# Fused multi-branch mixer block with modulated RMS norm, mLSTM, pooling and gating

A Trainium2 kernel in Tile, and a series of changes to it. Each change is traced through the code, then its result is given.

The kernel streams weight panels from DRAM: `Stream.load` brings a quarter panel into `wraw`, and `step` splits it into a rounded `hi` part on ScalarE and a remainder `lo` on VectorE. TensorE forms fp32-like products from three terms, `hi` by `hi`, `hi` by `lo` and `lo` by `hi`, into one of eight PSUM banks, and an evacuation function copies or activates the result. The opening phase computes the modulation, the RMS statistics and the first two `q` panels from unnormalised input, then corrects those rows and builds the normalised activations `self.h`. Further work runs as generators in `self.side`, which `tick` advances once per unit of a panel. Row-sized tiles share one tag with 33 slots; the scheduler derives the waits for data from each tile's writes and reads.

## The inputs

The reference program's inputs, by name, type and shape:

~~~text
x_prompt: float32 [1, 1024, 1024]
x_sample: float32 [8, 8, 1024]
c_prompt: float32 [1, 1024]
c_sample: float32 [8, 1024]
state_mlstm_C: float32 [1, 8, 4, 256, 256]
state_mlstm_n: float32 [1, 8, 4, 256]
state_mlstm_m: float32 [1, 8, 4]
state_pool: float32 [1, 8, 15, 1024]
w_mod: float32 [1, 1024, 3072]
b_mod: float32 [1, 3072]
norm_g: float32 [1, 1024]
w_in: float32 [1, 1024, 13320]
b_if: float32 [1, 8]
sgu_ln_g: float32 [1, 1024]
sgu_ln_b: float32 [1, 1024]
w_sgu: float32 [1, 4, 128, 128]
b_sgu: float32 [1, 4, 128]
mlstm_norm_g: float32 [1, 1024]
w_pool: float32 [1, 4, 256, 256]
pool_scale: float32 [1, 1024]
w_br_a: float32 [1, 1024, 1024]
w_br_b: float32 [1, 1024, 1024]
w_br_c: float32 [1, 1024, 1024]
w_out: float32 [1, 1024, 1024]
final_norm_g: float32 [1024]
~~~

## The kernel

This version passes the check below. Parts that the changes do not touch are left out, as marked.

~~~python
import numpy as np
import concourse.bacc as bacc
import concourse.bass as bass
import concourse.tile as tile
from concourse import mybir
from concourse.bass_utils import run_bass_kernel_spmd
F32 = mybir.dt.float32
F32R = mybir.dt.float32r
AF = mybir.ActivationFunctionType
ALU = mybir.AluOpType
PSUM = bass.MemoryType.PSUM
DRAM = bass.MemoryType.DRAM
D = 1024
TP = 1024
NB = 8
TS = 64
T = TP + TS
NH = 4
KT = 8
EPS = 1e-6
NEG = -1e30
GROUPS = ((0, 364), (364, 362), (726, 362))
WINDOWS = (2, 4, 8, 16)
PB = 15
SW = 1088
QK = 2
NQ = KT // QK
PW = 264
class Stream:
    def __init__(self, kb):
        self.kb = kb
        self.queue = []
        self.loads = []
        self.nload = 0
        self.nprep = 0
        self.ahead = 4
    def add(self, src, cols=256):
        p = dict(src=src, cols=cols, hi=None, lo=None, done=0)
        self.queue.append(p)
        for q in range(NQ):
            self.loads.append([p, q, None])
        return p
    def load(self):
        if self.nload >= len(self.loads):
            return
        ent = self.loads[self.nload]
        p, q, _ = ent
        t = self.kb.wraw.tile([128, QK, PW], F32, tag="raw", name=f"raw{self.nload}")
        self.kb.nc.sync.dma_start(t[:, :, : p["cols"]], p["src"][:, q * QK : (q + 1) * QK, :])
        ent[2] = t
        self.nload += 1
    def step(self, between=None):
        if self.nprep >= len(self.loads):
            return
        while self.nload < min(self.nprep + self.ahead, len(self.loads)):
            self.load()
        p, q, t = self.loads[self.nprep]
        kb = self.kb
        n = p["cols"]
        if p["hi"] is None:
            p["hi"] = kb.wsp.tile([128, KT, PW], F32R, tag="whi", name=f"whi{self.nprep}")
            p["lo"] = kb.wsp.tile([128, KT, PW], F32R, tag="wlo", name=f"wlo{self.nprep}")
        sl = slice(q * QK, (q + 1) * QK)
        hi = p["hi"][:, sl, :n]
        kb.A.copy(hi, t[:, :, :n])
        if between is not None:
            between()
        kb.V.tensor_tensor(out=p["lo"][:, sl, :n], in0=t[:, :, :n], in1=hi.bitcast(F32), op=ALU.subtract)
        p["done"] += 1
        self.loads[self.nprep][2] = None
        self.nprep += 1
        while self.nload < min(self.nprep + self.ahead, len(self.loads)):
            self.load()
    def need(self, p):
        while p["done"] < NQ:
            self.step()
    def ahead_of(self, p):
        i = self.queue.index(p) + 1
        return i < len(self.queue) and self.queue[i]["done"] < NQ
class Builder:
    def __init__(self, tc, ins, outs):
# ... lines 82 to 89 left out
        self.S = tc.nc.sync
        self.side = []
        self.uid = 0
    def nm(self, s):
        self.uid += 1
        return f"{s}_{self.uid}"
    def slot(self, shape, dt=F32, name="s"):
        n = int(np.prod(shape[1:]))
        assert n <= SW, shape
        t = self.slots.tile([128, SW], dt, tag="s", name=self.nm(name))
        v = t[: shape[0], :n]
        if len(shape) == 3:
            v = v.rearrange("p (a b) -> p a b", b=shape[2])
        elif len(shape) == 4:
            v = v.rearrange("p (a b c) -> p a b c", b=shape[2], c=shape[3])
        return v
    def ps(self):
        return self.psum.tile([128, 512], F32, tag="ps", name=self.nm("ps"))
    def const(self, shape, name, dt=F32):
        return self.consts.tile(shape, dt, name=name)
    def cload(self, key, shape=None, src=None):
        src = self.i[key] if src is None else src
        t = self.const(list(shape or src.shape), "c_" + key)
        self.S.dma_start(t, src)
        return t
    def split(self, src, hi, lo):
        self.A.copy(hi, src)
        self.V.tensor_tensor(out=lo, in0=src, in1=hi.bitcast(F32), op=ALU.subtract)
    def rsqrt(self, y, x, t):
        self.rsqrt_start(y, x)
        self.rsqrt_end(y, x, t)
    def rsqrt_start(self, y, x):
        p, n = x.shape
        self.G.tensor_tensor(out=y, in0=x, in1=self.mhalf[:p, :n], op=ALU.pow)
    def rsqrt_end(self, y, x, t):
        self.V.scalar_tensor_tensor(out=t, in0=y, scalar=-0.5, in1=x, op0=ALU.mult, op1=ALU.mult)
        self.V.tensor_tensor(out=t, in0=t, in1=y, op=ALU.mult)
        self.V.scalar_tensor_tensor(out=y, in0=t, scalar=1.5, in1=y, op0=ALU.add, op1=ALU.mult)
    def tick(self, n=1):
        for _ in range(n):
            while self.side:
                try:
                    next(self.side[0])
                    break
                except StopIteration:
                    self.side.pop(0)
            else:
                return
    def drain(self):
        while self.side:
            self.tick()
    def prep_some(self, panel, u, total):
        want = -(-NQ * (u + 2) // max(1, total - 1))
        nxt = self.st.queue.index(panel) + 1
        if nxt < len(self.st.queue):
            p = self.st.queue[nxt]
            while p["done"] < min(NQ, want):
                self.st.step()
    def b_panel(self, panel, acts, evac, nk=KT, kouter=False, hook=None):
        self.st.need(panel)
        hi, lo = panel["hi"], panel["lo"]
        units = [(f, g) for f in range(2) for g in range(3)]
        def mms(ps, f, g, k):
            g0, n = GROUPS[g]
            ah, al = acts[k]
            fs = slice(f * 128, f * 128 + 128)
            trip = ((hi, ah), (hi, al), (lo, ah))
            for j, (w, a) in enumerate(trip):
                self.PE.matmul(ps[:, :n], w[:, k, fs], a[:, g0 : g0 + n],
                               start=(k == 0 and j == 0), stop=(k == nk - 1 and j == 2))
        if kouter:
            pss = [self.ps() for _ in units]
            for k in range(nk):
                if hook is not None:
                    hook(k)
                for (f, g), p in zip(units, pss):
                    mms(p, f, g, k)
                self.prep_some(panel, k, nk)
            for (f, g), p in zip(units, pss):
                evac(f, g, p[:, : GROUPS[g][1]])
            return
        for u, (f, g) in enumerate(units):
            p = self.ps()
            for k in range(nk):
                mms(p, f, g, k)
            evac(f, g, p[:, : GROUPS[g][1]])
            self.prep_some(panel, u, len(units))
            self.tick()
    def a_panel(self, panel, acts, stack, evac, cols=256):
        self.st.need(panel)
        hi, lo = panel["hi"], panel["lo"]
        for t in range(9):
# ... lines 182 to 190 left out
            else:
# ... lines 192 to 195 left out
                r = self.tmp.tile([64, PW], F32, tag="smp", name=self.nm("smp"), bufs=2)
                self.A.copy(r[:, :cols], p[64:128, :cols])
                self.V.tensor_tensor(out=r[:, :cols], in0=r[:, :cols], in1=p[0:64, :cols], op=ALU.add)
                evac(t, r[:, :cols])
            self.prep_some(panel, t, 9)
            self.tick()
    def build(self):
        tc = self.tc
        with (
            tc.tile_pool(name="consts", bufs=1) as self.consts,
            tc.tile_pool(name="wraw", bufs=5) as self.wraw,
            tc.tile_pool(name="wsp", bufs=2) as self.wsp,
            tc.tile_pool(name="tmp", bufs=3) as self.tmp,
            tc.tile_pool(name="slots", bufs=33) as self.slots,
            tc.tile_pool(name="psum", bufs=8, space=PSUM) as self.psum,
            tc.tile_pool(name="dram", bufs=1, space=DRAM) as self.dram,
# ... lines 212 to 214 left out
    def dtile(self, shape, name):
        return self.dram.tile(shape, F32, name=name)
    def body(self):
        i = self.i
        self.st = st = Stream(self)
        pan = {}
        order = (["q"], ["va"], ["k"], ["v"], ["zb"], ["ob"])
        for (nm_,) in order:
            for n in range(4):
                g = nm_ == "zb" and n == 0
                src = i["w_zb0"] if g else i["w_in"][self.PANEL[nm_] + n]
                pan[nm_, n] = st.add(src, 264 if g else 256)
        for n in range(4):
            for nm_ in ("p", "zc"):
                pan[nm_, n] = st.add(i["w_in"][self.PANEL[nm_] + n])
        for n in range(4):
            for nm_ in ("u", "za"):
                pan[nm_, n] = st.add(i["w_in"][self.PANEL[nm_] + n])
        for n in range(12):
            pan["mg", n] = st.add(i["w_in"][self.PANEL["mg"] + n])
        for x in (2, 0, 1):
            for n in range(4):
                pan["br", x, n] = st.add(i["w_br"][x * 4 + n])
        for n in range(4):
            pan["out", n] = st.add(i["w_out"][n])
        self.pan = pan
        self.qd = self.dtile([8, 128, T], "qd")
        self.kd = self.dtile([8, 128, T], "kd")
        self.vd = self.dtile([T, D], "vd")
# ... lines 244 to 257 left out
    def start(self):
# ... lines 259 to 261 left out
        def ssload(k):
            if k < KT:
                raws[k] = [self.slot([128, 4, 256], name="ss") for _ in range(2)]
                for j in range(2):
                    S.dma_start(raws[k][j], i["w_ms"][k, j])
        def xload():
            k = len(xs)
            x = self.slot([128, T], name="x")
            S.dma_start(x, i["xT"][k])
            xs.append(x)
        ssload(0)
        sel = self.cload("sel")
# ... lines 274 to 276 left out
        for what in self.ORDER_DMA:
# ... lines 278 to 282 left out
            else:
                self.st.load()
        self.ident = self.cload("ident")
        zero = self.zero = self.const([128, 64], "zero")
# ... lines 287 to 290 left out
        G.memset(ones, 1.0)
        self.scs = self.slot([128, KT, 64], F32R, name="scs")
        V.tensor_copy(self.scs, zero.unsqueeze(1).to_broadcast([128, KT, 64]))
        sc = self.const([128, KT, 9], "sc")
        A.activation(sc, cT, AF.Tanh, scale=0.5)
        V.scalar_tensor_tensor(out=sc, in0=sc, scalar=1.0, in1=cT, op0=ALU.add, op1=ALU.mult)
        V.tensor_scalar(sc, sc, 0.5, None, ALU.mult)
        A.copy(self.scs[:, :, 0:9], sc)
        V.tensor_tensor(out=self.scs[:, :, 32:41], in0=sc, in1=self.scs[:, :, 0:9].bitcast(F32), op=ALU.subtract)
        am = self.const([128, KT, 9], "am")
        sm = self.const([128, KT, 9], "sm")
        xsp, xas = [], {}
        sqs = []
        smp = slice(TP, T)
        bview = lambda ap: ap.rearrange("p (b j) -> p b j", j=8)
        bcol = lambda ap: ap.unsqueeze(2).to_broadcast([128, 8, 8])
        wsp, pmod = {}, {}
        def split_mod(k):
            wsp[k] = []
            for j in range(2):
                hi = self.slot([128, 4, 256], F32R, name="ssh")
                lo = self.slot([128, 4, 256], F32R, name="ssl")
                self.split(raws[k][j], hi, lo)
                wsp[k].append((hi, lo))
            raws.pop(k)
        def mul_mod(k):
            p = pmod[k] = self.ps()
            w = wsp.pop(k)
            for kk in range(KT):
                for j in range(2):
                    PE.matmul(p[:64, :256], self.scs[:, kk, :], w[kk // 4][j][:, kk % 4, :],
                              start=(kk == 0 and j == 0), stop=(kk == KT - 1 and j == 1))
        def copy_mod(k):
            t = self.tmp.tile([64, PW], F32, tag="smp", name=self.nm("smp"), bufs=2)
            A.copy(t[:, :256], pmod[k][:64, :256])
            pmod[k] = t
        def turn_mod(k):
            t = pmod.pop(k)
            p = self.ps()
            for j in range(2):
                PE.matmul(p[:, j * 16 : j * 16 + 9], t[:, j * 128 : j * 128 + 128], sel, start=True, stop=True)
            V.tensor_scalar(sm[:, k, :], p[:, 0:9], bmod[:, 0, k : k + 1], None, ALU.add)
            V.tensor_scalar(am[:, k, :], p[:, 16:25], bmod[:, 1, k : k + 1], ng[:, k : k + 1], ALU.add, ALU.mult)
        def scale_x(k):
            x = xs[k]
            xa = xas[k] = self.slot([128, T], name="xa")
            V.tensor_scalar(xa[:, :TP], x[:, :TP], am[:, k, 0:1], None, ALU.mult)
            V.tensor_tensor(out=bview(xa[:, smp]), in0=bview(x[:, smp]), in1=bcol(am[:, k, 1:9]), op=ALU.mult)
            hi = self.slot([128, T], F32R, name="xhi")
            lo = self.slot([128, T], F32R, name="xlo")
            xsp.append((hi, lo))
            A.copy(hi, xa)
        def low_x(k):
            V.tensor_tensor(out=xsp[k][1], in0=xas[k], in1=xsp[k][0].bitcast(F32), op=ALU.subtract)
        def square(k):
            x = xs[k]
            xs[k] = None
            sq = self.slot([128, T], name="sq") if k else None
            if k == 0:
                sqs.append(self.slot([128, T], name="acc"))
                A.activation(sqs[0], x, AF.Square)
            else:
                A.activation(sq, x, AF.Square)
                G.tensor_tensor(out=sqs[0], in0=sqs[0], in1=sq, op=ALU.add)
        rs = self.const([128, 9], "rs")
        rb = self.slot([128, T], name="rb")
        def rms_sum():
            p = self.ps()
            for t in range(9):
                m = 128 if t < 8 else 64
                PE.matmul(p[:m, t : t + 1], sqs[0][:, t * 128 : t * 128 + m], ones, start=True, stop=True)
            ms = self.const([128, 9], "ms")
            rt = self.const([128, 9], "rt")
            V.memset(ms, 1.0)
            V.tensor_scalar(ms[:, :8], p[:, :8], 1.0 / D, EPS, ALU.mult, ALU.add)
            V.tensor_scalar(ms[:64, 8:9], p[:64, 8:9], 1.0 / D, EPS, ALU.mult, ALU.add)
            self.rsqrt(rs, ms, rt)
        def rms_rows():
            for b in range(3):
                p = self.ps()
                n = 0
                for t in range(4 * b, min(9, 4 * b + 4)):
                    m = 128 if t < 8 else 64
                    PE.matmul(p[:, n : n + m], rs[:m, t : t + 1].to_broadcast([m, 128]), self.ident[:m, :m],
                              start=True, stop=True)
                    n += m
                A.copy(rb[:, b * 512 : b * 512 + n], p[:, :n])
        def mms(w, sums, k):
            ah, al = xsp[k]
            for part in (0, 1):
                for u in range(6):
                    f, (g0, n) = u // 3, GROUPS[u % 3]
                    fs = slice(f * 128, f * 128 + 128)
                    for j, (ww, a) in enumerate(((1, al),) if part else ((1, ah), (0, ah))):
                        PE.matmul(sums[u][:, :n], w["hi" if ww else "lo"][:, k, fs], a[:, g0 : g0 + n],
                                  start=(k == 0 and part == 0 and j == 0), stop=(k == KT - 1 and part == 1))
        self.h = []
        self.hs = self.slot([128, KT, 128], F32R, name="hstack")
        def h_scale(k):
            if k < KT:
                x = xas[k]
                (V, G)[k % 2].tensor_tensor(out=x, in0=x, in1=rb, op=ALU.mult)
        def make_h(k):
            if k >= KT:
                return
            x = xas.pop(k)
            V.tensor_tensor(out=bview(x[:, smp]), in0=bview(x[:, smp]), in1=bcol(sm[:, k, 1:9]), op=ALU.add)
            hh = self.slot([128, T], F32R, name="hhi")
            hl = self.slot([128, T], F32R, name="hlo")
            A.activation(hh[:, :TP], x[:, :TP], AF.Identity, bias=sm[:, k, 0:1])
            A.copy(hh[:, smp], x[:, smp])
            h_scale(k + 2)
            V.scalar_tensor_tensor(out=hl[:, :TP], in0=x[:, :TP], scalar=sm[:, k, 0:1], in1=hh[:, :TP].bitcast(F32),
                                   op0=ALU.add, op1=ALU.subtract)
            V.tensor_tensor(out=hl[:, smp], in0=x[:, smp], in1=hh[:, smp].bitcast(F32), op=ALU.subtract)
            A.copy(self.hs[:, k, 0:64], hh[:, smp].bitcast(F32))
            G.tensor_copy(self.hs[:, k, 64:128], hl[:, smp].bitcast(F32))
            self.h.append((hh, hl))
        def shift_mm(w):
            p = self.ps()
            for k in range(KT):
                for j in ("hi", "lo"):
                    PE.matmul(p[:64, :256], self.scs2[:, k, :], w[j][:, k, :256],
                              start=(k == 0 and j == "hi"), stop=(k == KT - 1 and j == "lo"))
            t = self.tmp.tile([64, PW], F32, tag="smp", name=self.nm("smp"), bufs=2)
            A.copy(t[:, :256], p[:64, :256])
            return t
        def shift_turn(t):
            p = self.ps()
            for j in range(2):
                PE.matmul(p[:, j * 16 : j * 16 + 9], t[:, j * 128 : j * 128 + 128], sel, start=True, stop=True)
            sw = self.tmp.tile([128, 2, 9], F32, tag="sw", name=self.nm("sw"), bufs=2)
            V.tensor_copy(sw, p[:, 0:32].rearrange("p (f x) -> p f x", x=16)[:, :, 0:9])
            return sw
        def raw_rows(sums):
            rows = [self.slot([128, T], name="row") for _ in range(2)]
            for u in range(6):
                f, (g0, n) = u // 3, GROUPS[u % 3]
                if u % 2:
                    V.tensor_copy(rows[f][:, g0 : g0 + n], sums[u][:, :n])
                else:
                    A.copy(rows[f][:, g0 : g0 + n], sums[u][:, :n])
            return rows
        def finish_rows(n, rows, sw):
            for f in range(2):
                G.tensor_tensor(out=rows[f], in0=rows[f], in1=rb, op=ALU.mult)
            yield
            for f in range(2):
                r = rows[f]
                A.activation(r[:, :TP], r[:, :TP], AF.Identity, bias=sw[:, f, 0:1])
                V.tensor_tensor(out=bview(r[:, smp]), in0=bview(r[:, smp]), in1=bcol(sw[:, f, 1:9]), op=ALU.add)
                G.dma_start(self.qd[2 * n + f], r)
                yield
        w0, w1 = self.pan["q", 0], self.pan["q", 1]
        sums = [self.ps() for _ in range(6)]
        seq = self.ORDER_PE
        nxt = {"m": 0, "x": 0}
        todo = list(seq)
        ready = []
        def prepare():
            if not todo:
                return
            what = todo.pop(0)
            k = nxt[what]
            nxt[what] += 1
            if what == "m":
                split_mod(k)
            else:
                scale_x(k)
            ready.append((what, k))
        prepare()
        prepare()
        V.tensor_scalar(bmod[:, 1, :], bmod[:, 1, :], 1.0, None, ALU.add)
        turned = 0
        lows = []
        def low():
            k = len(lows)
            if k < len(xsp):
                low_x(k)
                lows.append(k)
        while ready:
            what, k = ready.pop(0)
            if what == "m":
                mul_mod(k)
                copy_mod(k)
                if k:
                    turn_mod(k - 1)
                    turned = k
                prepare()
                if k == KT - 2:
                    self.st.step()
            else:
                if k == 0:
                    low()
                if turned == KT - 1:
                    turn_mod(KT - 1)
                    turned = KT
                if k < KT - 1:
                    self.st.step(prepare)
                low()
                square(k)
                mms(w0, sums, k)
        self.scs2 = self.slot([128, KT, 64], F32R, name="scs2")
        V.tensor_copy(self.scs2, zero.unsqueeze(1).to_broadcast([128, KT, 64]))
        A.copy(self.scs2[:, :, 0:9], sm)
        V.tensor_tensor(out=self.scs2[:, :, 32:41], in0=sm, in1=self.scs2[:, :, 0:9].bitcast(F32), op=ALU.subtract)
        rows = raw_rows(sums)
        sums = [self.ps() for _ in range(6)]
        sw = []
        nh = 0
        for k in range(KT):
            mms(w1, sums, k)
            xsp[k] = None
            if k == 0:
                t = shift_mm(w0)
            if k == 1:
                sw.append(shift_turn(t))
                rms_sum()
            if k == 2:
                rms_rows()
                h_scale(0)
                h_scale(1)
            if 2 < k < 7:
                make_h(nh)
                make_h(nh + 1)
                nh += 2
            if k > 3:
                self.st.step()
        t = shift_mm(w1)
        rows2 = raw_rows(sums)
        sw.append(shift_turn(t))
        self.side = [finish_rows(0, rows, sw[0]), finish_rows(1, rows2, sw[1]), self.gen_gate()]
        self.b_panel(self.pan["q", 2], self.h, self.evac_rows(2, self.qd))
    def evac_rows(self, n, dst, scale=None):
        st = {}
        def evac(f, g, ps):
            g0, w = GROUPS[g]
            if g == 0:
                st[f] = self.slot([128, T], name="row")
            if scale is None:
                self.A.copy(st[f][:, g0 : g0 + w], ps)
            else:
                self.A.mul(st[f][:, g0 : g0 + w], ps, scale)
            if g == 2:
                self.G.dma_start(dst[2 * n + f], st.pop(f))
        return evac
    def gen_gate(self):
        i, V, S, PE = self.i, self.V, self.S, self.PE
        row = self.slot([9, D], name="gate")
        bm = self.slot([9, D], name="bgate")
        S.dma_start(bm, i["bmodg"].partition_broadcast(9))
        def load(n):
            if n == 4:
                return None
            w = []
            for j in range(2):
                raw = self.slot([128, 4, 256], name="wg")
                S.dma_start(raw, i["w_mg"][n][:, j * 4 : j * 4 + 4, :])
                w.append([raw, None, None])
            return w
        nxt = load(0)
        yield
        for n in range(4):
            w = nxt
            for j in range(2):
                w[j][1:] = [self.slot([128, 4, 256], F32R, name="wgs") for _ in range(2)]
                self.split(*w[j])
            nxt = load(n + 1)
            yield
            p = self.ps()
            for k in range(KT):
                for j in (1, 2):
                    PE.matmul(p[:64, :256], self.scs[:, k, :], w[k // 4][j][:, k % 4, :],
                              start=(k == 0 and j == 1), stop=(k == KT - 1 and j == 2))
            r = row[:, n * 256 : n * 256 + 256]
            self.A.copy(r, p[32:41, :256])
            V.tensor_tensor(out=r, in0=r, in1=p[0:9, :256], op=ALU.add)
            V.tensor_tensor(out=r, in0=r, in1=bm[:, n * 256 : n * 256 + 256], op=ALU.add)
            yield
        V.tensor_scalar(row, row, 0.5, None, ALU.mult)
        self.G.dma_start(self.gated, row)
        yield
    def inputs_of_mixers(self):
        i, V, A, G, S = self.i, self.V, self.A, self.G, self.S
        sg = self.slot([128, 2, NH, 128], name="sgc")
        self.w_sguT, self.bsgu = sg[:, 0], sg[:, 1]
        S.dma_start(self.w_sguT, i["w_sguT"])
        self.w_sguS = self.cload("w_sguS")
        cm = self.slot([128, 128], name="keep")
        S.dma_start(cm, i["keep"])
        cms = self.slot([64, 64], name="keepS")
        S.dma_start(cms, i["keepS"])
        S.dma_start(self.bsgu, i["b_sgu"].partition_broadcast(128))
        self.maskp = self.cload("maskp")
        self.masks = self.cload("masks")
        self.bmask = self.cload("bmask")
        self.bif = self.cload("b_ifT")
        self.sm0 = self.cload("state_mT")
        self.n0 = self.cload("state_nT")
        self.ngc = self.cload("mnorm_gT")
        self.psc = self.cload("pool_scaleT")
        self.invc = self.const([128, NH, 16], "invc")
        S.dma_start(self.invc, i["invcnt"].partition_broadcast(128))
        for n in range(3, 4):
            self.b_panel(self.pan["q", n], self.h, self.evac_rows(n, self.qd))
        for g in range(NH):
            V.tensor_tensor(out=self.w_sguT[:, g, :], in0=self.w_sguT[:, g, :], in1=cm, op=ALU.mult)
            V.tensor_tensor(out=self.w_sguS[:, g, :], in0=self.w_sguS[:, g, :], in1=cms, op=ALU.mult)
        V.tensor_scalar(self.bsgu, self.bsgu, 0.5, None, ALU.mult)
        V.tensor_scalar(self.ngc, self.ngc, 0.5, None, ALU.mult)
        V.tensor_scalar(self.psc, self.psc, 0.5, None, ALU.mult)
        self.drain()
        self.scs = None
        self.va = [self.slot([128, D], name="va") for _ in range(9)]
        for n in range(4):
            def evac(t, src, n=n):
                m = src.shape[0]
                A.activation(self.va[t][:m, n * 256 : n * 256 + 256], src, AF.Gelu_apprx_tanh)
            self.a_panel(self.pan["va", n], self.h, self.hs, evac)
        self.drain()
        self.side = [self.gen_ln(), self.gen_sgu()]
        for n in range(4):
            self.b_panel(self.pan["k", n], self.h, self.evac_rows(n, self.kd, 0.0625))
        for n in range(4):
            self.a_panel(self.pan["v", n], self.h, self.hs, self.evac_tok(n, self.vd, "copy"))
        self.drain()
        self.gsb = self.const([128, 9, 8], "gsb")
        for n in range(4):
            if n == 1:
                self.side = [self.gen_gates()]
            self.a_panel(self.pan["zb", n], self.h, self.hs, self.evac_tok(n, self.zd, "silu"),
                         cols=264 if n == 0 else 256)
        for n in range(4):
            self.a_panel(self.pan["ob", n], self.h, self.hs, self.evac_tok(n, self.od, "tanh"))
        self.drain()
    def evac_tok(self, n, dst, kind):
        V, A = self.V, self.A
        st = {}
        def evac(t, src):
            m = src.shape[0]
            if t % 4 == 0:
                st[0] = self.slot([128, 4, 256], name="tok")
            out = st[0][:m, t % 4, :]
            v = src[:, :256]
            if kind == "copy":
                if m == 64:
                    V.tensor_copy(out, v)
                else:
                    A.copy(out, v)
            elif kind == "tanh":
                A.activation(out, v, AF.Tanh, scale=0.5)
            else:
                th = self.tmp.tile([128, 364], F32, tag="tt", name=self.nm("th"), bufs=4)
                A.activation(th[:m, :256], v, AF.Tanh, scale=0.5)
                V.scalar_tensor_tensor(out=out, in0=th[:m, :256], scalar=1.0, in1=v, op0=ALU.add, op1=ALU.mult)
                if src.shape[1] > 256:
                    A.copy(self.gsb[:m, t, :], src[:, 256:264])
            cs = slice(n * 256, n * 256 + 256)
            if t == 8:
                self.G.dma_start(dst[TP:T, cs], out)
            elif t % 4 == 3:
                r0 = (t - 3) * 128
                self.G.dma_start(dst[r0 : r0 + 512, cs].rearrange("(c p) f -> p c f", p=128), st[0])
        return evac
    def gen_ln(self):
# ... lines 656 to 665 left out
        for t in range(9):
            m = 128 if t < 8 else 64
            b6 = self.tmp.tile([128, 2, 6], F32, tag="b6", name=self.nm("b6"))
# ... lines 669 to 684 left out
    def gen_sgu(self):
        V, G, PE = self.V, self.G, self.PE
        for f in range(8):
# ... lines 688 to 690 left out
            for b in range(3):
# ... lines 692 to 700 left out
                else:
                    PE.matmul(p[:, :64], self.va[8][:64, fs], self.w_sguS[:, g, :], start=True, stop=True)
                    V.scalar_tensor_tensor(
                        out=s[:, TP:T].rearrange("p (c t) -> p c t", t=8),
                        in0=p[:, :64].rearrange("p (c t) -> p c t", t=8), scalar=0.5,
                        in1=self.bsgu[:, g, 0:8].unsqueeze(1).to_broadcast([128, 8, 8]), op0=ALU.mult, op1=ALU.add)
# ... lines 707 to 709 left out
    def gen_gates(self):
# ... lines 711 to 729 left out
        yield
        A.activation(ab, ab, AF.Ln, bias=1.0)
        V.scalar_tensor_tensor(out=fr, in0=fr, scalar=0.0, in1=ab, op0=ALU.min, op1=ALU.subtract)
        yield
# ... lines 734 to 746 left out
        V.memset(mc, 0.0)
        V.tensor_tensor_scan(mo, cm[:, 127:TP:128], b[:, 127:TP:128], 0.0, ALU.max, ALU.add)
        V.tensor_copy(mc[:, 1:8], mo[:, 0:7])
        V.tensor_copy(mc[:, 8:16], self.sm0)
        G.dma_start(self.o["m_p"], mo[:, 7:8])
        yield
        parts = ((0, 8, 128, 0), (TP, 8, 8, 8))
        def view(r, p):
            o, c, l, j = p
            return r[:, o : o + c * l].rearrange("p (c l) -> p c l", l=l)
        def col(r, p):
            o, c, l, j = p
            return r[:, j : j + c].unsqueeze(2).to_broadcast([NH, c, l])
# ... lines 760 to 762 left out
        yield
        V.tensor_copy(me[:, 0:8], m[:, 127:TP:128])
        V.tensor_copy(me[:, 8:16], m[:, TP + 7 : T : 8])
        V.tensor_tensor(out=dec, in0=mc[:, :16], in1=me, op=ALU.subtract)
        A.activation(dec, dec, AF.Exp)
        G.dma_start(self.decd, dec)
        V.tensor_tensor(out=mns, in0=me[:, 8:16], in1=b[:, TP + 7 : T : 8], op=ALU.add)
        G.dma_start(self.o["m_s"], mns)
        yield
# ... lines 772 to 806 left out
    def pool_branch(self):
# ... lines 808 to 810 left out
        for g in range(4):
# ... lines 812 to 817 left out
            def evac_p(f, gr, ps, g=g, pbs=pbs, pss=pss):
                g0, n = GROUPS[gr]
                if gr == 0:
                    pbs[f] = self.slot([128, 16 + TP], name="pb")
                    pss[f] = self.tmp.tile([128, 8, 23], F32, tag="psb", name=self.nm("psb"), bufs=2)
                    sp = self.tmp.tile([128, 8, PB], F32, tag="spl", name=self.nm("spl"), bufs=2)
                    S.dma_start(sp, i["state_poolT"][2 * g + f])
                    G.memset(pbs[f][:, 0:16], 0.0)
                    G.tensor_copy(pss[f][:, :, 0:PB], sp)
                np_ = min(n, TP - g0)
                A.copy(pbs[f][:, 16 + g0 : 16 + g0 + np_], ps[:, :np_])
                if np_ < n:
                    A.copy(pss[f][:, :, PB:23], ps[:, np_:n].rearrange("p (b j) -> p b j", j=8))
            self.b_panel(self.pan["p", g], self.h, evac_p)
            gates = {}
            def gen_pool(g=g, w=w, pbs=pbs, pss=pss, gates=gates, wsl=wsl):
                pooled = {}
                for f in range(2):
                    pb, sb = pbs[f], pss[f]
                    cur, cs = pb, sb
                    bufs = [self.slot([128, 16 + TP], name="pa") for _ in range(2 if w > 2 else 1)]
                    sbufs = [self.tmp.tile([128, 8, 23], F32, tag="psa", name=self.nm("psa"), bufs=2) for _ in bufs]
                    sh = 1
                    lvl = 0
                    lo_ = 0
                    while sh < w:
                        nx, ns = bufs[lvl % 2], sbufs[lvl % 2]
                        lo_ += sh
                        V.tensor_tensor(out=nx[:, lo_:], in0=cur[:, lo_:], in1=cur[:, lo_ - sh : 16 + TP - sh], op=ALU.add)
                        V.tensor_tensor(out=ns[:, :, lo_:], in0=cs[:, :, lo_:], in1=cs[:, :, lo_ - sh : 23 - sh], op=ALU.add)
                        cur, cs = nx, ns
# ... lines 849 to 852 left out
                    po = self.slot([128, T], name="po")
                    V.scalar_tensor_tensor(out=po[:, 16:TP], in0=cur[:, 32:], scalar=1.0 / w, in1=pb[:, 32:],
                                           op0=ALU.mult, op1=ALU.subtract)
                    V.tensor_tensor(out=po[:, 0:16], in0=cur[:, 16:32], in1=self.invc[:, g, :], op=ALU.mult)
                    V.tensor_tensor(out=po[:, 0:16], in0=po[:, 0:16], in1=pb[:, 16:32], op=ALU.subtract)
                    V.scalar_tensor_tensor(out=po[:, TP:].rearrange("p (b j) -> p b j", j=8), in0=cs[:, :, PB:],
                                           scalar=1.0 / w, in1=sb[:, :, PB:], op0=ALU.mult, op1=ALU.subtract)
                    G.tensor_copy(npp[:, 2 * g + f, :], pb[:, 1 + TP :])
# ... lines 861 to 887 left out
            def evac_z(f, gr, ps, g=g, gates=gates):
                g0, n = GROUPS[gr]
                if gr == 0:
                    gates[f] = self.slot([128, T], name="zc")
                z = gates[f][:, g0 : g0 + n]
                A.activation(z, ps, AF.Tanh, scale=0.5)
                V.scalar_tensor_tensor(out=z, in0=z, scalar=1.0, in1=ps, op0=ALU.add, op1=ALU.mult)
            self.b_panel(self.pan["zc", g], self.h, evac_z)
    def merge_gates(self):
        V, A, G, S = self.V, self.A, self.G, self.S
        self.side += [self.gen_prompt(), self.gen_sample()]
        for n in range(4):
# ... lines 900 to 902 left out
            def evac_u(f, g, ps):
                g0, w = GROUPS[g]
                t = self.tmp.tile([128, 364], F32, tag="tt", name=self.nm("ev"), bufs=4)
                A.activation(t[:, :w], ps, AF.Gelu_apprx_tanh)
                s = ss[f][:, g0 : g0 + w]
                V.tensor_tensor(out=s, in0=s, in1=t[:, :w], op=ALU.mult)
            def evac_za(f, g, ps, n=n):
                g0, w = GROUPS[g]
                t = self.tmp.tile([128, 364], F32, tag="tt", name=self.nm("ev"), bufs=4)
# ... lines 912 to 922 left out
            def evac(f, g, ps, n=n):
                g0, w = GROUPS[g]
                if g == 0:
                    st[f] = self.slot([128, T], name="mg")
                A.activation(st[f][:, g0 : g0 + w], ps, AF.Tanh, scale=0.5)
                if g == 2:
                    G.dma_start(self.mgd[2 * n + f], st.pop(f))
# ... lines 930 to 935 left out
    def prep_y(self, x):
        self.acts = getattr(self, "acts", {})
        self.acts[x] = []
        for _ in range(3):
            self.prep_tile(x)
# ... lines 941 to 950 left out
    def free_and_prep(self, cur, x):
        def hook(k):
            if k > 1:
                self.prep_tile(x)
        return hook
    def lstm_tail(self, c, m, t1, st6, den, zb):
        V, G = self.V, self.G
        sm = self.tmp.tile([128, 8, NH], F32, tag="lsm", name=self.nm("lsm"), bufs=2)
        mv = self.tmp.tile([128, NH, 2], F32, tag="lmv", name=self.nm("lmv"), bufs=2)
# ... lines 960 to 974 left out
    def lstm_out(self, m, t1, t0):
        V, G, PE = self.V, self.G, self.PE
# ... lines 977 to 987 left out
    def weights_rows(self, c, m, t0, mask):
        rb = self.slot([128, 2, NH, m], name="rb")
        for j in range(2):
            self.S.dma_start(rb[:, j], self.rowd[j, :, t0 : t0 + m].partition_broadcast(128))
        return rb
    def gen_prompt(self):
        V, A, G, PE, S = self.V, self.A, self.G, self.PE, self.S
        C = [self.slot([128, NH, 258], name="C") for _ in range(2)]
        def loads(c):
            t0 = c * 128
            q = self.slot([128, 8, 128], name="qc")
            k = self.slot([128, 8, 128], name="kc")
            S.dma_start(q, self.qd[:, :, t0 : t0 + 128].rearrange("f p t -> p f t"))
            S.dma_start(k, self.kd[:, :, t0 : t0 + 128].rearrange("f p t -> p f t"))
            return q, k, self.weights_rows(c, 128, t0, self.maskp)
# ... lines 1003 to 1012 left out
        for c in range(8):
# ... lines 1014 to 1023 left out
            E = self.slot([128, 2, NH, 128], name="E")
# ... lines 1025 to 1044 left out
            st6 = self.tmp.tile([128, NH, 6], F32, tag="st6", name=self.nm("st6"), bufs=2)
            den = self.tmp.tile([128, NH], F32, tag="den", name=self.nm("den"), bufs=2)
# ... lines 1047 to 1084 left out
    def gen_sample(self):
# ... lines 1086 to 1097 left out
        E = self.slot([64, 2, NH, m], name="E")
# ... lines 1099 to 1145 left out
        st6 = self.tmp.tile([128, NH, 6], F32, tag="st6", name=self.nm("st6"), bufs=2)
        den = self.tmp.tile([128, NH], F32, tag="den", name=self.nm("den"), bufs=2)
# ... lines 1148 to 1152 left out
        pair, spl, kms, pns = {}, {}, {}, {}
        def load(n):
            if n >= 16:
                return
            h, b2 = divmod(n, 4)
            Ct = pair[n] = self.slot([128, 2, 2, 258], name="C0")
            for b in range(2):
                S.dma_start(Ct[:, b, :, 0:256], i["state_C"][2 * b2 + b, h].rearrange("(d p) e -> p d e", p=128))
            G.tensor_copy(Ct[:, :, :, 256], self.n0[:, h, 2 * b2 : 2 * b2 + 2, :])
            G.memset(Ct[:, :, :, 257:258], 0.0)
# ... lines 1163 to 1173 left out
        def parts(x):
            if x >= 32:
                return
            Cs = spl[x] = self.slot([128, 2, 2, 258], F32R, name="Cs")
            self.split(pair[x // 2][:, x % 2], Cs[:, 0], Cs[:, 1])
        def finish_head(h):
# ... lines 1180 to 1182 left out
            u = self.tmp.tile([64, PW], F32, tag="smp", name=self.nm("smp"), bufs=2)
# ... lines 1184 to 1234 left out
    def finish(self):
# ... lines 1236 to 1245 left out
                def evac(f, g, ps, x=x, xi=xi, n=n):
                    g0, w = GROUPS[g]
                    ft = 2 * n + f
                    if f not in mg:
                        mg[f] = self.slot([128, T], name="mgr")
                        S.dma_start(mg[f], self.mgd[x * 8 + ft])
                    if g == 0 and xi == 0:
                        merged[ft] = self.slot([128, T], name="merged")
                    m = mg[f][:, g0 : g0 + w]
                    d = merged[ft][:, g0 : g0 + w]
                    if xi == 0:
                        V.scalar_tensor_tensor(out=d, in0=m, scalar=1.0, in1=ps, op0=ALU.add, op1=ALU.mult)
                    else:
                        V.scalar_tensor_tensor(out=m, in0=m, scalar=1.0, in1=ps, op0=ALU.add, op1=ALU.mult)
                        V.tensor_tensor(out=d, in0=d, in1=m, op=ALU.add)
                    if xi == 2 and g == 2:
                        hi = self.slot([128, T], F32R, name="mhi")
                        lo = self.slot([128, T], F32R, name="mlo")
                        self.split(merged.pop(ft), hi, lo)
                        mh[ft] = (hi, lo)
# ... lines 1266 to 1310 left out
        for n in range(4):
            cs = slice(n * 256, n * 256 + 256)
            def evac(t, src, n=n, cs=cs):
                m = src.shape[0]
                gt = gp if t < 8 else gs
                tt = self.tmp.tile([128, 364], F32, tag="tt", name=self.nm("tt"), bufs=4)
                V.tensor_tensor(out=tt[:m, :256], in0=gt[:m, cs], in1=src, op=ALU.mult)
                V.tensor_tensor(out=xo[t][:m, cs], in0=xo[t][:m, cs], in1=tt[:m, :256], op=ALU.add)
                t2 = self.tmp.tile([128, 364], F32, tag="tt", name=self.nm("tt"), bufs=4)
                A.activation(t2[:m, :256], xo[t][:m, cs], AF.Square, accum_out=ssq[:m, t, n : n + 1])
                if n == 3:
                    for stage in (2, 1, 0):
                        if 0 <= t - stage:
                            final(t - stage, stage)
# ... lines 1325 to 1328 left out
_BLOCKS = (("mg", 0, 12), ("u", 3072, 4), ("va", 4096, 4), ("za", 5120, 4), ("q", 6144, 4), ("k", 7168, 4),
           ("v", 8192, 4), ("ob", 9216, 4), ("zb", 10240, 4), ("p", 11272, 4), ("zc", 12296, 4))
_PANEL = {}
# ... lines 1332 to 1338 left out
def _layout(x):
    a = {k: np.asarray(v) for k, v in x.items()}
    f = np.float32
    L = {}
# ... lines 1343 to 1353 left out
    def panels(w):
        n = w.shape[1] // 256
        return w.reshape(8, 128, n, 256).transpose(2, 1, 0, 3)
# ... lines 1357 to 1403 left out
_OUTS = {"y": (T, D), "C_p": (NH, 256, 256), "n_p": (128, NH, 2), "m_p": (NH, 1), "pool_p": (128, 8, PB),
         "C_s": (NB, NH, 256, 256), "n_s": (128, NH, 8, 2), "m_s": (NH, 8), "pool_s": (128, 8, 8, PB),
         "sgu": (TS, D)}
def kernel(**inputs):
    L = _layout(inputs)
    nc = bacc.Bacc("TRN2", target_bir_lowering=False, num_devices=1)
    arrays, ins, outs = {}, {}, {}
    for k, v in L.items():
        arrays[f"in_{k}_dram"] = v
        ins[k] = nc.dram_tensor(f"in_{k}_dram", v.shape, mybir.dt.from_np(v.dtype), kind="ExternalInput").ap()
    for n, (k, s) in enumerate(_OUTS.items()):
        outs[k] = nc.dram_tensor(f"out_{n}_dram", s, F32, kind="ExternalOutput").ap()
# ... lines 1416 to 1433 left out
~~~

## The check

Each version is built for the chip and then run in the instruction-level simulator with its race detector on. The run must end, and the outputs must be finite and agree with the reference within bounds. A version can fail by a data race (a PSUM bank conflict among them), a semaphore race, a deadlock, NaN or inf, wrong values, a read of memory that it has not written, or a refusal by the build. The simulator fills memory that was never written with NaN and refuses most reads of bytes that still belong to an earlier tile. Tile gives a tile its slot at its first write; tiles of one tag take their slots in the order in which the code first writes them, while other ready work may be reordered; a deadlock over slots is found when the kernel is built.

## Change 1, to the kernel above

~~~diff
--- before.py
+++ after.py
@@ -49,7 +49,7 @@
         self.kb.nc.sync.dma_start(t[:, :, : p["cols"]], p["src"][:, q * QK : (q + 1) * QK, :])
         ent[2] = t
         self.nload += 1
-    def step(self, between=None):
+    def step(self):
         if self.nprep >= len(self.loads):
             return
         while self.nload < min(self.nprep + self.ahead, len(self.loads)):
@@ -63,8 +63,6 @@
         sl = slice(q * QK, (q + 1) * QK)
         hi = p["hi"][:, sl, :n]
         kb.A.copy(hi, t[:, :, :n])
-        if between is not None:
-            between()
         kb.V.tensor_tensor(out=p["lo"][:, sl, :n], in0=t[:, :, :n], in1=hi.bitcast(F32), op=ALU.subtract)
         p["done"] += 1
         self.loads[self.nprep][2] = None
@@ -403,7 +401,7 @@
             V.scalar_tensor_tensor(out=hl[:, :TP], in0=x[:, :TP], scalar=sm[:, k, 0:1], in1=hh[:, :TP].bitcast(F32),
                                    op0=ALU.add, op1=ALU.subtract)
             V.tensor_tensor(out=hl[:, smp], in0=x[:, smp], in1=hh[:, smp].bitcast(F32), op=ALU.subtract)
-            A.copy(self.hs[:, k, 0:64], hh[:, smp].bitcast(F32))
+            G.tensor_copy(self.hs[:, k, 0:64], hh[:, smp].bitcast(F32))
             G.tensor_copy(self.hs[:, k, 64:128], hl[:, smp].bitcast(F32))
             self.h.append((hh, hl))
         def shift_mm(w):
@@ -431,16 +429,12 @@
                 else:
                     A.copy(rows[f][:, g0 : g0 + n], sums[u][:, :n])
             return rows
-        def finish_rows(n, rows, sw):
-            for f in range(2):
-                G.tensor_tensor(out=rows[f], in0=rows[f], in1=rb, op=ALU.mult)
-            yield
-            for f in range(2):
-                r = rows[f]
-                A.activation(r[:, :TP], r[:, :TP], AF.Identity, bias=sw[:, f, 0:1])
-                V.tensor_tensor(out=bview(r[:, smp]), in0=bview(r[:, smp]), in1=bcol(sw[:, f, 1:9]), op=ALU.add)
-                G.dma_start(self.qd[2 * n + f], r)
-                yield
+        def finish_rows(n, rows, sw, f):
+            r = rows[f]
+            G.tensor_tensor(out=r, in0=r, in1=rb, op=ALU.mult)
+            A.activation(r[:, :TP], r[:, :TP], AF.Identity, bias=sw[:, f, 0:1])
+            V.tensor_tensor(out=bview(r[:, smp]), in0=bview(r[:, smp]), in1=bcol(sw[:, f, 1:9]), op=ALU.add)
+            G.dma_start(self.qd[2 * n + f], r)
         w0, w1 = self.pan["q", 0], self.pan["q", 1]
         sums = [self.ps() for _ in range(6)]
         seq = self.ORDER_PE
@@ -462,12 +456,6 @@
         prepare()
         V.tensor_scalar(bmod[:, 1, :], bmod[:, 1, :], 1.0, None, ALU.add)
         turned = 0
-        lows = []
-        def low():
-            k = len(lows)
-            if k < len(xsp):
-                low_x(k)
-                lows.append(k)
         while ready:
             what, k = ready.pop(0)
             if what == "m":
@@ -477,18 +465,15 @@
                     turn_mod(k - 1)
                     turned = k
                 prepare()
-                if k == KT - 2:
-                    self.st.step()
             else:
-                if k == 0:
-                    low()
+                low_x(k)
                 if turned == KT - 1:
                     turn_mod(KT - 1)
                     turned = KT
-                if k < KT - 1:
-                    self.st.step(prepare)
-                low()
+                prepare()
                 square(k)
+                if k % 2 == 0:
+                    self.st.step()
                 mms(w0, sums, k)
         self.scs2 = self.slot([128, KT, 64], F32R, name="scs2")
         V.tensor_copy(self.scs2, zero.unsqueeze(1).to_broadcast([128, KT, 64]))
@@ -497,30 +482,26 @@
         rows = raw_rows(sums)
         sums = [self.ps() for _ in range(6)]
         sw = []
-        nh = 0
         for k in range(KT):
+            self.st.step() if k < 4 else None
             mms(w1, sums, k)
+        self.st.need(w1)
+        rms_sum()
+        rms_rows()
+        for w in (w0, w1):
+            sw.append(shift_turn(shift_mm(w)))
+        for f in range(2):
+            finish_rows(0, rows, sw[0], f)
+        rows = raw_rows(sums)
+        for f in range(2):
+            finish_rows(1, rows, sw[1], f)
+        h_scale(0)
+        h_scale(1)
+        for k in range(KT):
             xsp[k] = None
-            if k == 0:
-                t = shift_mm(w0)
-            if k == 1:
-                sw.append(shift_turn(t))
-                rms_sum()
-            if k == 2:
-                rms_rows()
-                h_scale(0)
-                h_scale(1)
-            if 2 < k < 7:
-                make_h(nh)
-                make_h(nh + 1)
-                nh += 2
-            if k > 3:
-                self.st.step()
-        t = shift_mm(w1)
-        rows2 = raw_rows(sums)
-        sw.append(shift_turn(t))
-        self.side = [finish_rows(0, rows, sw[0]), finish_rows(1, rows2, sw[1]), self.gen_gate()]
+            make_h(k)
         self.b_panel(self.pan["q", 2], self.h, self.evac_rows(2, self.qd))
+        self.side = [self.gen_gate()]
     def evac_rows(self, n, dst, scale=None):
         st = {}
         def evac(f, g, ps):
@@ -539,24 +520,17 @@
         row = self.slot([9, D], name="gate")
         bm = self.slot([9, D], name="bgate")
         S.dma_start(bm, i["bmodg"].partition_broadcast(9))
-        def load(n):
-            if n == 4:
-                return None
+        yield
+        for n in range(4):
             w = []
             for j in range(2):
                 raw = self.slot([128, 4, 256], name="wg")
                 S.dma_start(raw, i["w_mg"][n][:, j * 4 : j * 4 + 4, :])
-                w.append([raw, None, None])
-            return w
-        nxt = load(0)
-        yield
-        for n in range(4):
-            w = nxt
+                w.append([raw, self.slot([128, 4, 256], F32R, name="wgh"), self.slot([128, 4, 256], F32R, name="wgl")])
+            yield
             for j in range(2):
-                w[j][1:] = [self.slot([128, 4, 256], F32R, name="wgs") for _ in range(2)]
                 self.split(*w[j])
-            nxt = load(n + 1)
-            yield
+                yield
             p = self.ps()
             for k in range(KT):
                 for j in (1, 2):
@@ -599,8 +573,6 @@
         V.tensor_scalar(self.bsgu, self.bsgu, 0.5, None, ALU.mult)
         V.tensor_scalar(self.ngc, self.ngc, 0.5, None, ALU.mult)
         V.tensor_scalar(self.psc, self.psc, 0.5, None, ALU.mult)
-        self.drain()
-        self.scs = None
         self.va = [self.slot([128, D], name="va") for _ in range(9)]
         for n in range(4):
             def evac(t, src, n=n):
~~~

The change simplifies the opening phase: `low_x`, `step` and `prepare` run in plain order, the shift, `rms_sum` and `make_h` work follows the `w1` matmuls, and `gen_gate` is queued later and no longer drained before `va`. Two things are to be checked: whether the `slots` tiles live at once while `gen_gate` ticks during the `va` panels fit in 33, and whether `step` splits each quarter of `w1` before `mms` reads it.

`gen_gate` yields once after loading `bm`, then four times per `n`: raws, first split, second split, matmuls. The last `q` panel gives six ticks, up to the raws of `n` = 1. Nine ticks of the first `va` panel finish `n` = 1 and 2, load the raws of `n` = 3 at `t` = 7 and split `j` = 0 at `t` = 8. Live then are 16 `hhi`/`hlo`, `self.hs`, `self.scs`, `sgc`, `row`, `bm`, nine `va` and two `wg`: 32. `self.A.copy(hi, src)` gives `wgh` slot 33; the subtract into `wgl` needs a 34th.

That subtract itself reads `wg` and `wgh`. `scs`, `row` and `bm` are read later in `gen_gate`. The `h` tiles and `hs` serve the `k` and `v` panels, whose own slot tiles queue behind `wgl`. `va` and `sgc` wait for `gen_sgu`, whose row-sized `s` queues behind `wgl` too; the later `va` quarters, whose `lo` subtracts come after this one in VectorE's code order, fill `wraw` meanwhile. No slot comes free.

`step` runs at x rounds 0, 2, 4, 6 for `w0` and before `mms(w1, sums, k)` for `k` below 4, so quarter `k // 2` is split in time. The circle over `slots` remains.

Verdict: it deadlocks.

Result: the version deadlocked.

~~~text
DeadlockException: Deadlock detected!
Tile raw29_1928 (needed by I-1929, InstDMACopy from kernel.py::49) is waiting for a slot of tag 'raw' of pool 'wraw' (bufs=5); all of that tag's slots are held by raw24_1583, raw25_1615, raw26_1693, raw27_1759, raw28_1896.
[cut]
~~~

## Change 2, to the kernel above

~~~diff
--- before.py
+++ after.py
@@ -431,16 +431,12 @@
                 else:
                     A.copy(rows[f][:, g0 : g0 + n], sums[u][:, :n])
             return rows
-        def finish_rows(n, rows, sw):
-            for f in range(2):
-                G.tensor_tensor(out=rows[f], in0=rows[f], in1=rb, op=ALU.mult)
-            yield
-            for f in range(2):
-                r = rows[f]
-                A.activation(r[:, :TP], r[:, :TP], AF.Identity, bias=sw[:, f, 0:1])
-                V.tensor_tensor(out=bview(r[:, smp]), in0=bview(r[:, smp]), in1=bcol(sw[:, f, 1:9]), op=ALU.add)
-                G.dma_start(self.qd[2 * n + f], r)
-                yield
+        def finish_rows(n, rows, sw, f):
+            r = rows[f]
+            G.tensor_tensor(out=r, in0=r, in1=rb, op=ALU.mult)
+            A.activation(r[:, :TP], r[:, :TP], AF.Identity, bias=sw[:, f, 0:1])
+            V.tensor_tensor(out=bview(r[:, smp]), in0=bview(r[:, smp]), in1=bcol(sw[:, f, 1:9]), op=ALU.add)
+            G.dma_start(self.qd[2 * n + f], r)
         w0, w1 = self.pan["q", 0], self.pan["q", 1]
         sums = [self.ps() for _ in range(6)]
         seq = self.ORDER_PE
@@ -501,25 +497,28 @@
         for k in range(KT):
             mms(w1, sums, k)
             xsp[k] = None
-            if k == 0:
+            if k == 1:
                 t = shift_mm(w0)
-            if k == 1:
+            if k == 2:
                 sw.append(shift_turn(t))
                 rms_sum()
-            if k == 2:
+            if k == 3:
                 rms_rows()
                 h_scale(0)
                 h_scale(1)
-            if 2 < k < 7:
+            if k > 3:
+                self.st.step()
                 make_h(nh)
                 make_h(nh + 1)
                 nh += 2
-            if k > 3:
-                self.st.step()
         t = shift_mm(w1)
         rows2 = raw_rows(sums)
         sw.append(shift_turn(t))
-        self.side = [finish_rows(0, rows, sw[0]), finish_rows(1, rows2, sw[1]), self.gen_gate()]
+        for f in range(2):
+            finish_rows(0, rows, sw[0], f)
+        for f in range(2):
+            finish_rows(1, rows2, sw[1], f)
+        self.side = [self.gen_gate()]
         self.b_panel(self.pan["q", 2], self.h, self.evac_rows(2, self.qd))
     def evac_rows(self, n, dst, scale=None):
         st = {}
~~~

The change turns `finish_rows` from a side generator into direct calls before `b_panel`, and moves `shift_mm(w0)`, `rms_sum`, `rms_rows` and the `make_h` calls one round later. Two things are to be checked: whether `make_h` is called for all eight `k` before `b_panel` reads `self.h`, and whether `rb` and each `sw` entry are written before `finish_rows` reads them.

`nh` starts at 0, and `if k > 3:` holds at `k` = 4, 5, 6 and 7, each time with `make_h(nh)` and `make_h(nh + 1)`. Indices 0 to 7 are appended to `self.h`, all before the `b_panel` call. Each needs `xas[k]` multiplied by `rb`: `h_scale(0)` and `h_scale(1)` stand at `k == 3`, and every `make_h` calls `h_scale(k + 2)`, so each index is scaled once before its use.

`rms_sum` at `k == 2` forms `rs` from `sqs[0]`, which the first loop completed. `rms_rows` at `k == 3` copies 512, 512 and 64 columns, all 1088, into `rb`. `sw[0]` is appended at `k == 2` from `shift_mm(w0)` at `k == 1`, and `sw[1]` after the loop. The four `finish_rows` calls follow both appends, and the scheduler orders them from these writes and reads.

The first loop splits eight quarters, so a third `whi` is first written at `k` = 4. `shift_mm(w0)`, the last reader of `w0`, stands at `k == 1`, ahead of that write, and its slot comes back. In `slots`, `acc` is done with `rms_sum`, and each `mms(w1, sums, k)` returns two `xsp` tiles, ten of them before the first `make_h`. After the loop and `rows2`, the tiles `scs`, `scs2`, `rb`, eight `xa`, four rows, `hs` and sixteen `hhi`/`hlo` make 32, even if no `xa` were freed.

Verdict: it passes the check.

Result: the version passed the check.

## Change 3, on top of change 2

~~~diff
--- before.py
+++ after.py
@@ -403,7 +403,7 @@
             V.scalar_tensor_tensor(out=hl[:, :TP], in0=x[:, :TP], scalar=sm[:, k, 0:1], in1=hh[:, :TP].bitcast(F32),
                                    op0=ALU.add, op1=ALU.subtract)
             V.tensor_tensor(out=hl[:, smp], in0=x[:, smp], in1=hh[:, smp].bitcast(F32), op=ALU.subtract)
-            A.copy(self.hs[:, k, 0:64], hh[:, smp].bitcast(F32))
+            G.tensor_copy(self.hs[:, k, 0:64], hh[:, smp].bitcast(F32))
             G.tensor_copy(self.hs[:, k, 64:128], hl[:, smp].bitcast(F32))
             self.h.append((hh, hl))
         def shift_mm(w):
@@ -486,6 +486,7 @@
                 low()
                 square(k)
                 mms(w0, sums, k)
+        self.st.step()
         self.scs2 = self.slot([128, KT, 64], F32R, name="scs2")
         V.tensor_copy(self.scs2, zero.unsqueeze(1).to_broadcast([128, KT, 64]))
         A.copy(self.scs2[:, :, 0:9], sm)
@@ -554,8 +555,8 @@
             for j in range(2):
                 w[j][1:] = [self.slot([128, 4, 256], F32R, name="wgs") for _ in range(2)]
                 self.split(*w[j])
+            yield
             nxt = load(n + 1)
-            yield
             p = self.ps()
             for k in range(KT):
                 for j in (1, 2):
~~~

The change moves one `hs` copy to GpSimd, adds a `self.st.step()` after the first matmul loop, and puts the `yield` in `gen_gate` ahead of `load(n + 1)`. Two things are to be checked: whether the next panels' `whi` and `wlo` tiles can get a slot, with `bufs=2`, given where `shift_mm` reads `w0` and `w1`, and whether each `wg` tile is loaded before `split` reads it.

In the first loop `self.st.step(prepare)` runs at x rounds 0 to 6 and `self.st.step()` once at m round 6: eight quarters, so `w0` and `w1` hold both `whi` slots. The added `self.st.step()` is the ninth; its `kb.A.copy(hi, t[:, :, :n])` first writes a third `whi`. The first slot to come back is that of `w0`, last read by `shift_mm(w0)` at `k == 1` of the second loop.

`shift_mm(w0)` takes its bank after the six new `sums`. Six old banks and two new ones fill 8; the third new one waits until `raw_rows(sums)` has read the old. Those copies become ready only after `mms(w0, sums, 7)`, while the ninth quarter's raw was requested by the end of the fifth step. The weight copy is earlier in the code, and `tc.manual_schedule()` around `self.body()` keeps each engine in code order, so it stands ahead on ScalarE. VectorE's copies stand behind the `lo` subtract, which needs `hi`.

In `gen_gate`, `load(0)` precedes the first `yield`, and `load(n + 1)` comes one round before its split, so `wg` is sound. The weight copy waits for `shift_mm(w0)`, that for a bank, the bank for `raw_rows`, and `raw_rows` for the weight copy.

Verdict: it deadlocks.

Result: the version deadlocked.

~~~text
DeadlockException: Deadlock detected!
Tile raw13_917 (needed by I-918, InstDMACopy from kernel.py::49) is waiting for a slot of tag 'raw' of pool 'wraw' (bufs=5); all of that tag's slots are held by raw10_670, raw11_696, raw12_745, raw8_606, raw9_638.
Tile whi8_741 (needed by I-743, InstTensorCopy from kernel.py::65) is waiting for a slot of tag 'whi' of pool 'wsp' (bufs=2); all of that tag's slots are held by whi0_459, whi4_596.
Tile ps_127_761 (needed by I-769, InstMatmult from kernel.py::385) is waiting for a slot of tag 'ps' of pool 'psum' (bufs=8); all of that tag's slots are held by ps_125_759, ps_126_760, ps_28_219, ps_29_220, ps_30_221, ps_31_222, ps_32_223, ps_33_224.
If the tiles on a line above must be live at the same time, raise bufs= for their tag or give some of them another tag.
[cut]
~~~

## Change 4, on top of change 2

~~~diff
--- before.py
+++ after.py
@@ -49,7 +49,7 @@
         self.kb.nc.sync.dma_start(t[:, :, : p["cols"]], p["src"][:, q * QK : (q + 1) * QK, :])
         ent[2] = t
         self.nload += 1
-    def step(self, between=None):
+    def step(self):
         if self.nprep >= len(self.loads):
             return
         while self.nload < min(self.nprep + self.ahead, len(self.loads)):
@@ -63,8 +63,6 @@
         sl = slice(q * QK, (q + 1) * QK)
         hi = p["hi"][:, sl, :n]
         kb.A.copy(hi, t[:, :, :n])
-        if between is not None:
-            between()
         kb.V.tensor_tensor(out=p["lo"][:, sl, :n], in0=t[:, :, :n], in1=hi.bitcast(F32), op=ALU.subtract)
         p["done"] += 1
         self.loads[self.nprep][2] = None
@@ -403,7 +401,7 @@
             V.scalar_tensor_tensor(out=hl[:, :TP], in0=x[:, :TP], scalar=sm[:, k, 0:1], in1=hh[:, :TP].bitcast(F32),
                                    op0=ALU.add, op1=ALU.subtract)
             V.tensor_tensor(out=hl[:, smp], in0=x[:, smp], in1=hh[:, smp].bitcast(F32), op=ALU.subtract)
-            A.copy(self.hs[:, k, 0:64], hh[:, smp].bitcast(F32))
+            G.tensor_copy(self.hs[:, k, 0:64], hh[:, smp].bitcast(F32))
             G.tensor_copy(self.hs[:, k, 64:128], hl[:, smp].bitcast(F32))
             self.h.append((hh, hl))
         def shift_mm(w):
@@ -458,12 +456,6 @@
         prepare()
         V.tensor_scalar(bmod[:, 1, :], bmod[:, 1, :], 1.0, None, ALU.add)
         turned = 0
-        lows = []
-        def low():
-            k = len(lows)
-            if k < len(xsp):
-                low_x(k)
-                lows.append(k)
         while ready:
             what, k = ready.pop(0)
             if what == "m":
@@ -473,18 +465,14 @@
                     turn_mod(k - 1)
                     turned = k
                 prepare()
-                if k == KT - 2:
-                    self.st.step()
             else:
-                if k == 0:
-                    low()
+                low_x(k)
                 if turned == KT - 1:
                     turn_mod(KT - 1)
                     turned = KT
-                if k < KT - 1:
-                    self.st.step(prepare)
-                low()
+                prepare()
                 square(k)
+                self.st.step()
                 mms(w0, sums, k)
         self.scs2 = self.slot([128, KT, 64], F32R, name="scs2")
         V.tensor_copy(self.scs2, zero.unsqueeze(1).to_broadcast([128, KT, 64]))
@@ -493,10 +481,8 @@
         rows = raw_rows(sums)
         sums = [self.ps() for _ in range(6)]
         sw = []
-        nh = 0
         for k in range(KT):
             mms(w1, sums, k)
-            xsp[k] = None
             if k == 1:
                 t = shift_mm(w0)
             if k == 2:
@@ -504,20 +490,20 @@
                 rms_sum()
             if k == 3:
                 rms_rows()
-                h_scale(0)
-                h_scale(1)
             if k > 3:
                 self.st.step()
-                make_h(nh)
-                make_h(nh + 1)
-                nh += 2
         t = shift_mm(w1)
-        rows2 = raw_rows(sums)
         sw.append(shift_turn(t))
         for f in range(2):
             finish_rows(0, rows, sw[0], f)
+        rows = raw_rows(sums)
         for f in range(2):
-            finish_rows(1, rows2, sw[1], f)
+            finish_rows(1, rows, sw[1], f)
+        h_scale(0)
+        h_scale(1)
+        for k in range(KT):
+            xsp[k] = None
+            make_h(k)
         self.side = [self.gen_gate()]
         self.b_panel(self.pan["q", 2], self.h, self.evac_rows(2, self.qd))
     def evac_rows(self, n, dst, scale=None):
@@ -568,6 +554,7 @@
             yield
         V.tensor_scalar(row, row, 0.5, None, ALU.mult)
         self.G.dma_start(self.gated, row)
+        self.scs = None
         yield
     def inputs_of_mixers(self):
         i, V, A, G, S = self.i, self.V, self.A, self.G, self.S
~~~

The change calls `step` once per `x` round, runs `low_x` directly, moves `h_scale` and `make_h` after both `finish_rows` pairs, and clears `self.scs` at the end of `gen_gate`. Two things are to be checked: whether the tiles of `xsp`, `xas`, `rows`, `rb` and `hs` fit in the 33 `slots` until `make_h` is done, and whether `step` splits each quarter of `w0` and `w1` before `mms` reads it.

After the first loop `slots` serves `scs`, `scs2`, `acc`, `rb`, eight `xa` and sixteen `xsp` tiles: 28. The first `rows` pair makes 30 and the second pair 32, with no release counted. `make_h` comes after the last `mms(w1, sums, k)`, the last reader of `xsp`, so sixteen slots return. `hs`, first written in `make_h`, and sixteen `hhi`/`hlo` add 17, at most 33 even if no `xa` or row were freed.

Each x round runs `self.st.step()` before `mms(w0, sums, k)`, so quarters 0 to `k` are split where quarter `k // 2` is read. Eight rounds make eight quarters: those of `w1` fall in rounds 4 to 7, before the second loop. The next panel's `whi` is first written at `k` = 4, after `shift_mm(w0)`, the last reader of `w0`, at `k == 1`.

In `gen_gate`, `self.scs = None` follows the matmuls of `n` = 3, the last there to read `self.scs`; it drops only the name. `rb` is written at `k == 3`, ahead of `finish_rows` and `h_scale`.

Verdict: it passes the check.

Result: the version passed the check.
